# A change to a kernel

A Trainium2 kernel in raw Bass. Each change is traced through the code before it is run; then its result is given, and at the end why.

## The inputs

From the reference program:

~~~python
D_MODEL = 1024
BATCH = 1
SEQ = 256
DEPTH = 2
D_MIX = D_MODEL
HEAD_DIM = 64
A_HEADS = 6
A_DIM = A_HEADS * HEAD_DIM
IDX_HEADS = 4
IDX_DIM = 64
TOPK_MAX = 256
Q_BLOCK = 128
B_HEADS = 6
B_DK = 64
B_DV = 64
B_DIM = B_HEADS * B_DV
HGRN_CHUNK = 64
C_GROUPS = 4
C_DIM = D_MIX - A_DIM - B_DIM
C_GROUP_DIM = C_DIM // C_GROUPS
C_CHUNK = 128
ROPE_THETA = 10000.0
F_DENSE = 2816
N_EXPERTS = 8
TOP_K = 2
F_EXPERT = 3584
N_DENSE = (DEPTH + 1) // 2
N_MOE = DEPTH // 2
EPS = 1e-6
IN_WIDTHS = (A_DIM, HEAD_DIM, HEAD_DIM, IDX_HEADS * IDX_DIM, IDX_DIM, IDX_HEADS, B_HEADS * B_DK, B_HEADS * B_DK, B_HEADS * B_DV, B_HEADS * B_DV, 2 * C_DIM)
IN_DIM = sum(IN_WIDTHS)
N_HEADS = 16
HEAD_DIM_2 = D_MODEL // N_HEADS
HD = N_HEADS * HEAD_DIM_2
ROT_DIM = HEAD_DIM_2 // 4
ROPE_THETA_2 = 500000.0
N_KV_GROUPS = 2
HEADS_PER_GROUP = N_HEADS // N_KV_GROUPS
CMP_LEN = 32
CMP_STRIDE = 16
CMP_HIDDEN = 256
SLC_LEN = 64
SLC_TOPK = 16
WIN = 512
D_FF = 2816
CONV_W = 3
RMS_EPS = 1e-6
def setup_inputs(seed=0):
    out = dict(first_inputs(seed))
    for name, value in second_inputs(seed + 1).items():
        if name != "x":
            out[name + "_2"] = value
    return out
def setup_inputs(seed=0):
    import zlib
    import numpy as np
    out = dict(_drawn_inputs(seed))
    spreads = {}
    factors = {'hgrn_out_norm': 5.776,
     'gmlp_vnorm_g': 6.969,
     'gmlp_vnorm_b': 5.397,
     'gmlp_b_s': 8.0,
     'a_norm_2': 4.771,
     'a_b_f_2': 2.905,
     'a_q_gain_2': 8.0,
     'a_k_gain_2': 7.431,
     'kv_norm_2': 8.0,
     'kc_pe_2': 8.0,
     'vc_pe_2': 62.87,
     'kc_gain_2': 22.422,
     'ks_gain_2': 8.0,
     'kw_gain_2': 8.0,
     'b_norm_2': 8.0,
     'b_b_gate_2': 47.689,
     'b_q_gain_2': 8.0,
     'f_norm_2': 2.732,
     'f_conv_b_2': 5.722}
    for name, (base, spread) in spreads.items():
        noise = np.random.default_rng([zlib.crc32(name.encode()), seed]).standard_normal(out[name].shape)
        drawn = base * np.exp(spread * noise) if base else spread * noise
        out[name] = __import__('jax').numpy.asarray(drawn.astype(out[name].dtype))
    for name, factor in factors.items():
        out[name] = (out[name] * factor).astype(out[name].dtype)
    return out
~~~

## The kernel

This version passes the check below. Parts that the changes do not touch are left out, as marked.

~~~python
from contextlib import ExitStack, contextmanager
import numpy as np
import concourse.bass as bass
from concourse import mybir
F32 = mybir.dt.float32
F32R = mybir.dt.float32r
I32 = mybir.dt.int32
U32 = mybir.dt.uint32
ALU = mybir.AluOpType
ACT = mybir.ActivationFunctionType
AX = mybir.AxisListType
P = 128
D = 1024
KC = D // P
T = 256
TB = T // P
HD = 64
# ... lines 18 to 22 left out
B_HEADS = 6
BD = B_HEADS * HD
# ... lines 25 to 34 left out
FG = 512
NT = FG // P
DG = 256
RAW = 6
HI = 4
SLOT = 2048
# ... lines 41 to 83 left out
    def __init__(self, parts, count, lead=0):
        self.lead = lead
        self.parts, self.nth, self.first, self.last, self._at = [], [], [], [], []
# ... lines 87 to 105 left out
class Counts:
    def __init__(self, eng):
        self.eng, self.waited, self.signalled, self.turns = eng, {}, {}, []
    def _value(self, count, sem):
        for i, rates in self.turns:
            if sem in rates:
                count = i * rates[sem] + count
        return count
    def got(self, sem, k=1):
        self.waited[sem] = self.waited.get(sem, 0) + k
        return self._value(self.waited[sem], sem)
    def sent(self, sem, k=1):
        self.signalled[sem] = self.signalled.get(sem, 0) + k
        return self._value(self.signalled[sem], sem)
    @contextmanager
    def loop(self, n, rates):
        before = (dict(self.waited), dict(self.signalled))
# ... lines 123 to 126 left out
        for now, was in zip((self.waited, self.signalled), before):
            for sem, count in list(now.items()):
                one = count - was.get(sem, 0)
                assert one in (0, rates.get(sem, 0)), (sem.name, one, rates.get(sem, 0))
                now[sem] += one * (n - 1)
def build(nc, a, consts, out):
    with ExitStack() as ctx:
        def semaphore(name):
            return ctx.enter_context(nc.semaphore(name))
# ... lines 136 to 138 left out
        class Routed:
            def __init__(self, of):
                self.picked = semaphore(f"{of}_picked")
                self.gathered = semaphore(f"{of}_gathered")
                self.xg_hi_ready = semaphore(f"{of}_xg_hi_ready")
                self.xg_ready = semaphore(f"{of}_xg_ready")
                self.back_tr = semaphore(f"{of}_back_tr")
                self.back_sb = semaphore(f"{of}_back_sb")
                self.silu_done = semaphore(f"{of}_silu_done")
                self.act_rows = semaphore(f"{of}_act_rows")
                self.act_tr = semaphore(f"{of}_act_tr")
                self.act_hi = semaphore(f"{of}_act_hi")
                self.act_cols = semaphore(f"{of}_act_cols")
                self.out_sb = semaphore(f"{of}_out_sb")
                self.scattered = semaphore(f"{of}_scattered")
                self.taken = semaphore(f"{of}_taken")
        overflow_pass, main_pass = Routed("over"), Routed("main")
        raw_full = [semaphore(f"raw_full{r}") for r in range(RAW)]
# ... lines 157 to 163 stand in the diff
        conv_free = semaphore("conv_free")
        cmp_free = semaphore("cmp_free")
        w_used = semaphore("w_used")
# ... lines 167 to 187 left out
        cond_ready = semaphore("cond_ready")
# ... lines 189 to 231 left out
        cond_cols = semaphore("cond_cols")
# ... lines 233 to 257 left out
        ld_mod = semaphore("ld_mod")
# ... lines 259 to 264 left out
        with nc.sbuf_tensor("raw", [P, RAW, SLOT], F32) as raw:
            pass
        w_lo = sb("w_lo", [P, RAW, SLOT], F32R)
        w_hi = sb("w_hi", [P, HI, SLOT], F32R)
# ... lines 269 to 274 left out
        mix = sb("mix", [P, TB, D])
# ... lines 276 to 278 left out
        arena = sb("arena", [P, 11520])
        ps = ctx.enter_context(nc.psum_tensor("ps", [P, 8, 512], F32))
        ident = const[:, C_ID:C_ID + P]
        ones = const[:, C_M01 + P:C_M01 + 2 * P]
# ... lines 283 to 287 left out
        class Cut:
            def __init__(self, t, at=0):
                self.t, self.at = t, at
            def __call__(self, size_, rows=P, **dims):
                s = self.t[0:rows, self.at:self.at + size_]
                self.at += size_
                assert self.at <= self.t.shape[1], self.at
                if dims:
                    keys = list(dims)
                    s = s.rearrange(f"p ({' '.join(keys)} rest_) -> p {' '.join(keys)} rest_", **dims)
                return s
# ... lines 299 to 328 left out
        condT = sm(8)
# ... lines 330 to 344 left out
        ar.at = a1
        h_QK = ar(1536)
        h_W = ar(1536, i=2)
# ... lines 348 to 354 stand in the diff
        h_lb = Cut(arena, a1 + 6144)(768, b=2)
        h_t3 = Cut(arena, a1 + 5376)(768, b=2)
        h_O = Cut(arena, a1)(768, b=2)
        h_sq = Cut(arena, a1 + 768)(768, b=2)
        h_sg = Cut(arena, a1 + 1536)(768, b=2)
        ar.at = a1 + 3072
# ... lines 361 to 364 left out
        ar.at = 0
# ... lines 366 to 376 left out
        ar.at = b2 + 2048
# ... lines 378 to 381 left out
        ar.at = b2
# ... lines 383 to 386 left out
        ar.at = b2
# ... lines 388 to 415 left out
        count = {"all": 0, "scored": 0, "outs": 0}
# ... lines 417 to 434 left out
        ar.at = a1
# ... lines 436 to 458 left out
        def linear_slots(w, n):
            got = []
            for f0 in range(0, n, FG):
                nf = min(FG, n - f0)
                nk = KC if nf <= FG // 2 else KC // 2
                got += [(nk, nf, rows(w, c, nk, f0, nf)) for c in range(0, KC, nk)]
            return got
        block = ctx.enter_context(nc.Block())
# ... lines 467 to 474 stand in the diff
            s["fa_out"] = linear_slots(a["a_w_out_2"][0], D)
            s["kv"] = linear_slots(a["kv_w_2"], KV_DIM)
# ... lines 477 to 479 left out
            s["nsa_in"] = linear_slots(a["b_w_in_2"][0], NSA_DIM)
            s["nsa_out"] = linear_slots(a["b_w_out_2"][0], D)
# ... lines 482 to 488 stand in the diff
        LAST = len(GROUPS) - 1
# ... lines 490 to 493 left out
        LEN, BASE = [], {}
        for name in ORDER:
            BASE[name] = len(LEN)
            if name in SL:
                LEN += [nk * nf for nk, nf, _ in SL[name]]
            elif name in ("over", "moe"):
                LEN += [SLOT] * MOE_SLOTS
# ... lines 501 to 519 stand in the diff
                for g in range(N_GROUPS):
                    load(rows(wg, 0, KC, g * DG, DG), KC, DG)
                    load(rows(wu, 0, KC, g * DG, DG), KC, DG)
                    if g:
                        down(g - 1)
                down(N_GROUPS - 1)
# ... lines 526 to 537 left out
            for name in ORDER:
# ... lines 539 to 543 left out
                elif name == "over":
                    sp.wait_ge(overflow_known, 1)
                    more_than_128 = sp.value_load(overflow[0:1, 0:1], min_val=0, max_val=1)
                    with sp.If(more_than_128 > 0):
# ... lines 548 to 554 stand in the diff
                elif name == "moe":
                    experts()
                else:
# ... lines 558 to 564 stand in the diff
        @block.gpsimd
        def _(pool):
            counts = Counts(pool)
            got, sent = counts.got, counts.sent
            def load(dst, src, sem, **how):
                pool.dma_start(dst, src, **how).then_inc(sem, 16)
            load(const[:, :], consts, ld_const)
            load(X[:, :, :], a["x"][0].rearrange("(b p) n -> p b n", p=P), ld_x)
            load(cond_rows, a["c"][0].rearrange("(k p) -> k p", p=P), ld_first)
            load(posi[:, 0:2], a["positions"][0].rearrange("(b p) -> p b", p=P), ld_first,
                 allow_slow_non_contiguous=True)
            load(router, a["moe_w_router"][0].rearrange("(c p) e -> p c e", p=P), ld_first)
# ... lines 577 to 589 stand in the diff
                    gain_row(a["g_norm_mix"][l])
                if l:
                    pool.wait_ge(lp_free, got(lp_free))
# ... lines 593 to 606 stand in the diff
                load(dst, a[name][0].partition_broadcast(P), ld_lp)
            for dst, name in ((ksg, "ks_gain_2"), (kwg, "kw_gain_2"), (kcg, "kc_gain_2")):
                load(dst, a[name].partition_broadcast(P), ld_lp)
            load(bgate, a["b_b_gate_2"][0].partition_broadcast(P), ld_lp)
# ... lines 611 to 631 left out
        def _(act):
            counts = Counts(act)
            got, sent = counts.got, counts.sent
# ... lines 635 to 642 stand in the diff
                n[0] += 1
            def upto(k):
                while n[0] <= min(k, stop[0] - 1):
                    split()
            def linear(name):
                upto(BASE[name] + len(SL[name]) - 1 + HI - 1)
            def experts(to, base):
                def silu(i, k):
                    act.wait_ge(w_used, k + 1)
                    if i:
                        act.wait_ge(to.act_rows, got(to.act_rows))
                    act.activation(e_gate, ps[:, 0, :], ACT.Silu).then_inc(to.silu_done, 1)
                def act_high():
                    act.wait_ge(to.act_tr, got(to.act_tr))
                    act.activation(aT_hi[:, :, 0:P], ps[:, 2, :].rearrange("p (j t) -> p j t", j=NT),
                                   ACT.Copy).then_inc(to.act_hi, 1)
                def gathered_high(e):
                    x0 = e % 2 * P
                    act.wait_ge(to.gathered, got(to.gathered))
                    for k in range(2):
                        act.activation(xT_hi[:, 4 * k:4 * k + 4, x0:x0 + P],
                                       ps[:, 6 + k, :].rearrange("p (c t) -> p c t", c=4),
                                       ACT.Copy).then_inc(to.xg_hi_ready, 1)
                def back_columns():
                    act.wait_ge(to.back_tr, got(to.back_tr))
                    act.activation(backT, ps[:, 3, 0:T], ACT.Copy).then_inc(to.back_sb, 1)
                def expert_rows(k):
                    act.wait_ge(w_used, k + 1)
                    act.activation(e_out.rearrange("p (k n) -> p k n", k=2), ps[:, 4:6, :],
                                   ACT.Copy).then_inc(to.out_sb, 1)
                upto(base + 1)
                gathered_high(0)
                for i, (e, g) in enumerate(GROUPS):
# ... lines 676 to 683 left out
                    if g == 4:
                        upto(k + 5 + HI - 1)
                        back_columns()
                        if e + 1 < N_EXPERTS:
# ... lines 688 to 693 stand in the diff
            def to_columns(first=0, bank=0):
                for k in range(first // 2, 4):
                    c = max(first, 2 * k)
                    act.wait_ge(tr_psum, got(tr_psum))
                    act.activation(xT_hi[:, c:2 * k + 2, :],
                                   ps[:, bank + k, :].rearrange("p (k t) -> p k t", k=2)[:, c - 2 * k:2, :],
                                   ACT.Copy).then_inc(xT_hi_ready, 1)
            def square_sums(src):
                for b in range(TB):
                    act.activation(H[:, b, :], src[:, b, :], ACT.Square, accum_out=sumsq[:, b:b + 1]).then_inc(sumsq_ready, 1)
# ... lines 704 to 707 left out
            def norm():
                act.wait_ge(x_ready, got(x_ready))
                square_sums(X)
                root(rstd)
                to_columns()
            def attend(at, bufs, Ts, places_of, heads=()):
# ... lines 714 to 723 left out
                def copies(i):
# ... lines 725 to 728 left out
                    if kind == "heads":
                        dst, last_use = next(heads)
# ... lines 731 to 759 left out
            def dense(name, conv):
                for g in range(N_GROUPS):
                    k = BASE[name] + gate_slot(g)
                    upto(k + 1 + HI - 1)
                    h = g % 2 * 512
                    if conv:
                        act.wait_ge(conv_done, got(conv_done))
                        gate = cgate[:, h:h + 512]
                    else:
                        act.wait_ge(w_used, k + 1)
                        gate = ps[:, g % 2 * 2, :]
                    act.activation(act_g[:, h:h + 512], gate, ACT.Silu).then_inc(silu_done, 1)
                    if g >= 2:
                        act.wait_ge(w_used, BASE[name] + gate_slot(g - 1) + 3)
                    act.wait_ge(act_prod, got(act_prod))
                    act.activation(aT_hi[:, h // T:h // T + 2, :], act_f[:, h:h + 512].rearrange("p (j t) -> p j t", j=2),
                                   ACT.Copy).then_inc(act_hi, 1)
                upto(BASE[name] + 3 * N_GROUPS - 1 + HI - 1)
# ... lines 778 to 784 left out
            rotary_sines()
            def cond_columns():
# ... lines 787 to 795 stand in the diff
                attend(dsa[l], att_bufs, att_T, dsa_places)
                if l:
# ... lines 798 to 815 left out
                act.activation(h_kk, z[:, :, BF:BF + BD], ACT.Sigmoid, scale=-1.0).then_inc(kk_sig, 1)
                act.wait_ge(rec_tr, got(rec_tr))
                act.activation(h_QK, ps[:, 5:8, :].rearrange("p k n -> p (k n)"), ACT.Copy).then_inc(rec_cols, 1)
# ... lines 819 to 824 left out
                act.activation(h_sg, z[:, :, BG:BG + BD], ACT.Silu).then_inc(gate_silu, 1)
# ... lines 826 to 828 left out
                act.wait_ge(ws_tr, got(ws_tr))
                act.activation(wsT.rearrange("p g n -> p (g n)"), ps[:, 0, :], ACT.Copy).then_inc(ws_sb, 1)
# ... lines 831 to 842 stand in the diff
                        act.activation(ew[:, 1:2], ew[:, 0:1], ACT.Exp).then_inc(gate_exp, 1)
                    act.wait_ge(overflow_known, 1)
                    more_than_128 = act.value_load(overflow[0:1, 0:1], min_val=0, max_val=1)
                    stop[0] = BASE["moe"]
                    with act.If(more_than_128 > 0):
                        experts(overflow_pass, BASE["over"])
                    with act.Else():
                        act.wait_ge(w_hi_ready, ROUTED)
                        act.sem_inc(w_hi_ready, MOE_SLOTS)
                        act.wait_ge(w_hi_ready, ROUTED + MOE_SLOTS)
# ... lines 853 to 895 left out
            act.activation(zn[:, :, D:NSA_DIM], zn[:, :, D:NSA_DIM], ACT.Sigmoid).then_inc(gates_sig, 1)
            linear("kc")
            root(stat_a)
            for i in range(2):
                act.wait_ge(w_used, BASE["kc"] + 2 * i + 2)
                act.activation(hid[i], ps[0:2 * N_CMP, (6, 4)[i], 0:256], ACT.Gelu_apprx_tanh).then_inc(hid_sb, 1)
            for i in range(2):
                act.wait_ge(hid_tr, got(hid_tr))
                act.activation(hidT[i], ps[:, (7, 5)[i], 0:64].rearrange("p (c n) -> p c n", c=2)[:, :, 0:2 * N_CMP],
                               ACT.Copy).then_inc(hid_cols, 1)
# ... lines 906 to 908 left out
            act.activation(kcT[:, :, 0:N_CMP], ps[:, 1, 0:32].rearrange("p (g n) -> p g n", g=2)[:, :, 0:N_CMP],
                           ACT.Copy).then_inc(kc_sb, 1)
# ... lines 911 to 914 left out
        def _(pe):
# ... lines 916 to 918 left out
            def slot(nk):
# ... lines 920 to 927 stand in the diff
                return pe.matmul(out_, ll, rh, start=False, stop=stop)
            def linear(name, blocks=TB, cond=False, between={}):
                f = gi = 0
                slots = SL[name]
                i = 0
                while i < len(slots):
                    nk, nf, _ = slots[i]
                    per = KC // nk
                    if gi >= 2:
                        pe.wait_ge(lin_evac, got(lin_evac))
                    for part in range(per):
                        hi, lo = slot(nk)
                        for k in range(nk):
                            c = part * nk + k
                            for b in range(blocks):
                                if cond:
                                    xh, xl = (x[:, c // 2, c % 2 * P:c % 2 * P + P] for x in (xT_hi, xT_lo))
                                else:
                                    xh, xl = (x[:, c, b * P:(b + 1) * P] for x in (xT_hi, xT_lo))
                                last = three(ps[:, 2 * (gi % 2) + b, 0:nf], xh, xl, hi[:, k, :], lo[:, k, :],
                                             c == 0, c == KC - 1)
                        last.then_inc(w_used, 1)
                    if gi in between:
                        between[gi]()
                    i += per
                    gi += 1
                got(lin_evac, min(2, gi))
# ... lines 955 to 963 left out
            def attend(at, bufs, Ts, ops):
# ... lines 965 to 1022 left out
                for k in range(n + 4):
                    if at.lead <= k - 3 < n:
                        transposed(k - 3)
                    if k < n and at.parts[k][0] != "heads":
                        scores(k)
# ... lines 1028 to 1034 stand in the diff
                        for c in range(KC):
                            last = three(ps[:, g % 2 * 2 + m, j * T:(j + 1) * T], hi[:, c, j * P:(j + 1) * P],
                                         lo[:, c, j * P:(j + 1) * P], xT_hi[:, c, :], xT_lo[:, c, :],
                                         c == 0, c == KC - 1)
                    last.then_inc(w_used, 1)
                def down(g):
                    pe.wait_ge(act_ready, got(act_ready))
                    hi, lo = slot(2)
                    for k in range(2):
                        j = g % 2 * 2 + k
                        for b in range(TB):
                            for half in range(2):
                                last = three(ps[:, 4 + 2 * b + half, :], aT_hi[:, j, b * P:(b + 1) * P],
                                             aT_lo[:, j, b * P:(b + 1) * P], hi[:, k, half * 512:(half + 1) * 512],
                                             lo[:, k, half * 512:(half + 1) * 512], g == 0 and k == 0,
                                             g == N_GROUPS - 1 and k == 1)
                    last.then_inc(w_used, 1)
                for g in range(N_GROUPS):
                    for m in range(2):
# ... lines 1054 to 1059 stand in the diff
                    x0 = e % 2 * P
                    hi, lo = slot(4)
                    for k in range(4):
                        c = 4 * part + k
                        last = three(ps[:, bank, :], xT_hi[:, c, x0:x0 + P], xT_lo[:, c, x0:x0 + P], hi[:, k, :],
                                     lo[:, k, :], c == 0, c == KC - 1)
                    last.then_inc(w_used, 1)
                def hidden_columns():
                    pe.wait_ge(to.act_rows, got(to.act_rows))
                    for j in range(NT):
                        last = pe.transpose(ps[:, 2, j * P:(j + 1) * P], e_act[:, j * P:(j + 1) * P], ident)
                    last.then_inc(to.act_tr, 1)
                def down(g):
                    pe.wait_ge(to.act_cols, got(to.act_cols))
                    for part in range(2):
# ... lines 1075 to 1082 left out
                        last.then_inc(w_used, 1)
# ... lines 1084 to 1095 left out
                def scatter(e, b):
# ... lines 1097 to 1104 left out
                    last.then_inc(to.scattered, 1)
                pe.wait_ge(to.picked, got(to.picked))
                gather(0)
                for i, (e, g) in enumerate(GROUPS):
                    if g == 0:
                        pe.wait_ge(to.xg_ready, got(to.xg_ready, 2))
                    if i:
                        pe.wait_ge(to.silu_done, got(to.silu_done))
# ... lines 1113 to 1124 left out
                    if g == 4:
                        pe.wait_ge(to.picked, got(to.picked))
                        back_columns()
# ... lines 1128 to 1133 stand in the diff
                pe.wait_ge(to.taken, 2 * N_EXPERTS)
            pe.wait_ge(ld_const, 16)
# ... lines 1136 to 1143 stand in the diff
                pe.wait_ge(heads_ready, got(heads_ready))
                for i, col in enumerate([AQ, AQ + P, AQ + 2 * P, None, IQ, IQ + P, None]):
                    for b in range(TB):
                        x = k_twice[:, i // 4, b].rearrange("p s d -> p (s d)") if col is None else z[:, b, col:col + P]
# ... lines 1148 to 1179 left out
                def products(level):
                    W = h_W[:, level % 2, :]
                    bank = 4 + 2 * (level % 2)
# ... lines 1183 to 1224 left out
                for b in range(TB):
                    for g in range(C_GROUPS):
                        c = CU + C_DIM + g * HD
                        last = pe.matmul(ps[:, 2 + b, g * HD:(g + 1) * HD], wsT[:, g, :], z[:, b, c:c + HD],
# ... lines 1229 to 1240 stand in the diff
                            for x in (xT_hi, xT_lo):
                                last = pe.matmul(ps[:, 4, b * 8:b * 8 + 8], x[:, c, b * P:(b + 1) * P].bitcast(F32),
                                                 router[:, c, :], start=c == 0 and x is xT_hi,
# ... lines 1244 to 1251 left out
                    pe.matmul(ps[:, 5, 16:24], ones, chosen[:, 1, :], start=False, stop=True).then_inc(places, 1)
# ... lines 1253 to 1256 left out
                    with pe.Else():
                        pe.wait_ge(w_used, ROUTED)
                        pe.sem_inc(w_used, MOE_SLOTS)
                        pe.wait_ge(w_used, ROUTED + MOE_SLOTS)
# ... lines 1261 to 1364 left out
        def _(dve):
# ... lines 1366 to 1368 left out
            stop = [ROUTED]
# ... lines 1370 to 1376 stand in the diff
                while n[0] <= min(k, stop[0] - 1):
                    split()
            def step(ins):
                ins.then_inc(dve_step, 1)
                dve.wait_ge(dve_step, sent(dve_step))
# ... lines 1382 to 1390 left out
            def linear(name, evac, between={}):
                f = gi = i = 0
                slots = SL[name]
                while i < len(slots):
                    nk, nf, _ = slots[i]
                    per = KC // nk
                    upto(BASE[name] + i + per - 1 + 2)
                    dve.wait_ge(w_used, BASE[name] + i + per)
                    evac(gi, 2 * (gi % 2), f, nf)
                    if gi in between:
                        between[gi]()
                    f += nf
                    i += per
                    gi += 1
# ... lines 1405 to 1411 left out
            def inv_root(o, x, width, overlapped=None):
# ... lines 1413 to 1415 left out
                if overlapped:
# ... lines 1417 to 1429 stand in the diff
                    stt(H[:, b, :], X[:, b, :], rstd[:, b:b + 1], scale, ALU.mult, ALU.mult)
                    if adaptive:
# ... lines 1432 to 1437 stand in the diff
                    step(dve.tensor_copy(z[:, 0, f:f + nf], ps[:, bank, 0:nf]))
                    dve.tensor_copy(z[:, 1, f:f + nf], ps[:, bank + 1, 0:nf]).then_inc(lin_evac, 1)
                    dve.wait_ge(lin_evac, sent(lin_evac))
                return evac
            def into_residual(gate):
                def evac(gi, bank, f, nf):
                    for b in range(TB):
# ... lines 1445 to 1447 left out
                        else:
                            tt(X[:, b, f:f + nf], X[:, b, f:f + nf], ps[:, bank + b, 0:nf], ALU.add)
                    beat().then_inc(lin_evac, 1)
                    dve.wait_ge(lin_evac, sent(lin_evac))
# ... lines 1452 to 1459 stand in the diff
                dve.wait_ge(cond_cols, sent(cond_cols))
                mods[0] += 16
                dve.wait_ge(ld_mod, mods[0])
                flat = arena[:, 0:3 * D]
                def evac(gi, bank, f, nf):
                    dve.tensor_tensor(flat[:, f:f + nf], flat[:, f:f + nf], ps[:, bank, 0:nf], ALU.add).then_inc(lin_evac, 1)
                    dve.wait_ge(lin_evac, sent(lin_evac))
                linear(name, evac)
            def beat():
                return dve.tensor_copy(tick[:, 1:2], tick[:, 0:1])
# ... lines 1470 to 1492 left out
            def attend(at, bufs, places_of, ops):
# ... lines 1494 to 1509 left out
                def scaled(i):
# ... lines 1511 to 1513 left out
                    total, inverse = rowsum[:, s % 4, 0:nh], rinv[:, s % 4, 0:nh]
# ... lines 1515 to 1550 left out
            def dense(name, conv):
                for g in range(N_GROUPS):
                    k = BASE[name] + gate_slot(g)
                    h = g % 2 * 512
                    cols = slice(h, h + 512)
                    upto(k + 2)
                    up = ps[:, g % 2 * 2 + 1, :]
                    if conv:
                        for m, dst in ((0, cgate), (1, cval)):
                            dve.wait_ge(w_used, k + m + 1)
                            for j in range(2):
                                c = m * 22 + 2 * g + j
                                w = [convT[:, t * 44 + c:t * 44 + c + 1] for t in range(4)]
                                last = taps(dst[:, h + j * T:h + (j + 1) * T],
                                            ps[:, g % 2 * 2 + m, j * T:(j + 1) * T], w)
                                if j == 0 or m == 1:
                                    step(last)
                                else:
                                    last.then_inc(conv_done, 1)
                            if m == 0:
                                upto(k + 1 + 2)
                        up = cval[:, cols]
                    else:
                        upto(k + 1 + 2)
                        dve.wait_ge(w_used, k + 2)
                    dve.wait_ge(silu_done, got(silu_done))
                    dve.tensor_tensor(act_f[:, cols], act_g[:, cols], up, ALU.mult).then_inc(act_prod, 1)
                    dve.wait_ge(act_hi, got(act_hi))
                    dve.tensor_tensor(aT_lo[:, h // T:h // T + 2, :], act_f[:, cols].rearrange("p (j t) -> p j t", j=2),
                                      aT_hi[:, h // T:h // T + 2, :].bitcast(F32), ALU.subtract).then_inc(act_ready, 1)
                upto(BASE[name] + 3 * N_GROUPS - 1 + 2)
                dve.wait_ge(w_used, BASE[name] + 3 * N_GROUPS)
# ... lines 1583 to 1664 left out
                angles(posf[:, b:b + 1], const[:, C_INV1:C_INV1 + 32], 32, sin1[:, b, :], cos1[:, b, :])
            beat().then_inc(angles_ready, 1)
# ... lines 1667 to 1680 stand in the diff
                    for c0, nh in ((AQ, 7), (IQ, 5)):
                        rope(z[:, b, c0:c0 + nh * HD].rearrange("p (h d) -> p h d", h=nh), nh, 32,
# ... lines 1683 to 1687 left out
                for b in range(TB):
# ... lines 1689 to 1696 left out
                    if b == 0:
                        beat().then_inc(idx_taken, 1)
# ... lines 1699 to 1761 left out
                def place_level(level):
# ... lines 1763 to 1771 left out
                    for a_ in range(2):
                        dst = halves(h_A[:, 768 * a_:768 * a_ + 768], level)[1].rearrange("p (u n) m -> p u n m", u=6)
# ... lines 1774 to 1797 left out
                dve.tensor_tensor(ws, ws, const[:, C_M01:C_M01 + P].unsqueeze(1).to_broadcast([P, 4, P]), ALU.mult).then_inc(ws_masked, 1)
# ... lines 1799 to 1810 left out
                dve.tensor_tensor(V, V, vn_b.unsqueeze(1).to_broadcast([P, TB, C_DIM]), ALU.add).then_inc(v_normed, 1)
# ... lines 1812 to 1817 left out
                dve.tensor_tensor(mix[:, :, 2 * BD:D], g_t, z[:, :, CU:CU + C_DIM], ALU.mult).then_inc(rows_ready, 1)
                dve.wait_ge(rows_ready, sent(rows_ready))
                beat().then_inc(lp_free, 1)
                dve.wait_ge(lp_free, sent(lp_free))
# ... lines 1822 to 1834 stand in the diff
                    dve.wait_ge(router_logits, got(router_logits))
                    step(dve.tensor_copy(logits.rearrange("p b e -> p (b e)"), ps[:, 4, 0:16]))
# ... lines 1837 to 1852 left out
                    beat().then_inc(chosen_places, 1)
# ... lines 1854 to 1868 left out
                    with dve.Else():
                        for sem, total, more in ((w_lo_ready, ROUTED, MOE_SLOTS), (dve_step, made, added)):
                            dve.wait_ge(sem, total)
                            dve.sem_inc(sem, more)
# ... lines 1873 to 1882 stand in the diff
            dve.wait_ge(x_ready, sent(x_ready))
            dve.wait_ge(sumsq_ready, got(sumsq_ready, 2))
# ... lines 1885 to 1889 left out
            beat().then_inc(gain_free, 1)
# ... lines 1891 to 1899 left out
            beat().then_inc(angles_ready, 1)
            dve.wait_ge(angles_ready, sent(angles_ready))
            beat().then_inc(x_ready, 1)
# ... lines 1903 to 1997 left out
            def blocks():
                dve.wait_ge(raw_sb, got(raw_sb, 4))
                for i in range(2):
                    for side in range(2):
                        part = slice(side * HD, (side + 1) * HD)
                        src = rawT[i][part, :].rearrange("p (g n l s) -> p s l g n", g=2, l=8, s=2)[:, side]
# ... lines 2004 to 2087 left out
~~~

## The check

Each version is built for the chip and then run in the instruction-level simulator with its race detector on. The run must end, and the outputs must be finite and agree with the reference within bounds. A version can fail by a data race, a semaphore race, a deadlock, NaN or inf, wrong values, a read of memory that it has not written, or a refusal by the build. The simulator fills memory that was never written with NaN and refuses most reads of bytes that still belong to an earlier tile.

## Change 1, to the kernel above

~~~diff
--- before.py
+++ after.py
@@ -157,7 +157,13 @@
         w_lo_ready = semaphore("w_lo_ready")
         result = semaphore("result")
         gain_free = semaphore("gain_free")
-        mod_free = semaphore("mod_free")
+        shift_free = semaphore("shift_free")
+        gate_free = semaphore("gate_free")
+        ada_used = semaphore("ada_used")
+        ada_out = semaphore("ada_out")
+        ada_rows = semaphore("ada_rows")
+        pool_step = semaphore("pool_step")
+        ld_bias = semaphore("ld_bias")
         lp_free = semaphore("lp_free")
         lb_free = semaphore("lb_free")
         ws_free = semaphore("ws_free")
@@ -348,7 +354,7 @@
         ar.at = a1 + 6144
         h_A = ar(1536)
         h_AX = ar(768)
-        h_LF = Cut(arena)(768, b=2)
+        h_LF = mix[:, :, 0:BD]
         h_t1 = Cut(arena, a1 + 3072)(768, b=2)
         h_t2 = Cut(arena, a1 + 3840)(768, b=2)
         h_kk = Cut(arena, a1 + 4608)(768, b=2)
@@ -467,8 +473,8 @@
         def linears():
             s = {}
             for l in range(2):
-                for half in range(2):
-                    s[f"ada{l}{half}"] = linear_slots(a["w_ada"][l, :, half * 3 * D:(half + 1) * 3 * D], 3 * D)
+                if l == 0:
+                    s["ada00"] = linear_slots(a["w_ada"][0, :, 0:2 * D], 2 * D)
                 s[f"in{l}"] = linear_slots(a["w_in"][l], IN_DIM)
                 s[f"out{l}"] = linear_slots(a["w_out"][l], D)
             s["fa_in"] = linear_slots(a["a_w_in_2"][0], FA_DIM)
@@ -482,7 +488,7 @@
             return s
         SL = linears()
         N_GROUPS = F_DENSE // DG
-        ORDER = ["ada00", "in0", "out0", "ada01", "ffn0", "ada10", "in1", "out1", "ada11", "over", "moe",
+        ORDER = ["ada00", "in0", "out0", "ffn0", "in1", "out1", "over", "moe",
                  "fa_in", "fa_out", "conv0", "kv", "nsa_in", "kc", "vc", "nsa_out", "conv1"]
         E_GROUPS = F_EXPERT // FG
         GROUPS = [(e, g) for e in range(N_EXPERTS) for g in range(E_GROUPS)]
@@ -501,19 +507,56 @@
             else:
                 LEN += [SLOT] * (3 * N_GROUPS)
         ROUTED = BASE["over"]
+        AFTER, PARTS = {}, {}
+        pool_slots = []
+        def part(name, l, half, gate, after):
+            c0 = half * 3 * D + (2 * D if gate else 0)
+            slots = linear_slots(a["w_ada"][l, :, c0:c0 + (D if gate else 2 * D)], D if gate else 2 * D)
+            PARTS[name] = len(pool_slots), len(slots)
+            for slot_, k in zip(slots, after):
+                AFTER.setdefault(k, []).append(len(pool_slots))
+                pool_slots.append(slot_)
+        for l in range(2):
+            k = BASE[f"in{l}"]
+            part(f"gate{l}0", l, 0, True, range(k + 1, k + 9, 2))
+            part(f"shift{l}1", l, 1, False, [k + 11] * 8)
+            if l == 0:
+                k = BASE["ffn0"]
+                part("gate01", 0, 1, True, range(k + 1, k + 9, 2))
+                part("shift10", 1, 0, False, range(k + 9, k + 25, 2))
+            else:
+                part("gate11", 1, 1, True, [BASE["out1"] + 3] * 4)
+        RING, RING_POOL, OWNER = [], [], []
+        for k in range(len(LEN)):
+            RING.append(len(OWNER))
+            OWNER.append((w_used, k + 1))
+            for j in AFTER.get(k, ()):
+                RING_POOL.append(len(OWNER))
+                OWNER.append((ada_used, j + 1))
+        def filled(n):
+            return raw_full[n % RAW], 16 * (n // RAW + 1)
         @block.sync
         def _(sp):
             counts = Counts(sp)
             got, sent = counts.got, counts.sent
             n = 0
-            def load(src, nk, nf):
+            def fill(src, nk, nf):
                 nonlocal n
                 r = n % RAW
                 if n >= RAW:
-                    sp.wait_ge(w_used, n - RAW + 1)
+                    user, used = OWNER[n - RAW]
+                    sp.wait_ge(user, used)
                 dst = raw[:, r, 0:nk * nf].rearrange("p (k f) -> p k f", k=nk)
                 sp.dma_start(dst, src).then_inc(raw_full[r], 16)
                 n += 1
+            k = 0
+            def load(src, nk, nf):
+                nonlocal k
+                fill(src, nk, nf)
+                for j in AFTER.get(k, ()):
+                    nk, nf, src = pool_slots[j]
+                    fill(src, nk, nf)
+                k += 1
             def dense(wg, wu, wd):
                 def down(g):
                     load(rows(wd, 2 * g, 2, 0, D), 2, D)
@@ -548,7 +591,7 @@
                         experts()
                     with sp.Else():
                         for r, sem in enumerate(raw_full):
-                            total = 16 * ((ROUTED - 1 - r) // RAW + 1)
+                            total = 16 * ((RING[ROUTED] - 1 - r) // RAW + 1)
                             sp.wait_ge(sem, total)
                             sp.sem_inc(sem, 16 * MOE_SLOTS // RAW)
                             sp.wait_ge(sem, total + 16 * MOE_SLOTS // RAW)
@@ -558,7 +601,7 @@
                     l = int(name[-1])
                     w = a["f_w_up_2"][l]
                     dense(w[:, 0:F_DENSE], w[:, F_DENSE:2 * F_DENSE], a["f_w_down_2"][l])
-            assert n == len(LEN)
+            assert n == len(OWNER) and k == len(LEN)
             sp.wait_ge(result, got(result))
             sp.dma_start(out[0].rearrange("(b p) n -> p b n", p=P), X[:, :, :]).then_inc(stored, 16)
             sp.wait_ge(stored, 16)
@@ -577,13 +620,33 @@
             def gain_row(src):
                 pool.wait_ge(gain_free, got(gain_free))
                 load(gain, src.partition_broadcast(P), ld_gain)
-            def ada_bias(l, half):
-                if (l, half) != (0, 0):
-                    pool.wait_ge(mod_free, got(mod_free))
-                load(arena[:, 0:3 * D], a["b_ada"][l, half * 3 * D:(half + 1) * 3 * D].partition_broadcast(P),
-                     ld_mod)
+            load(arena[:, 0:2 * D], a["b_ada"][0, 0:2 * D].partition_broadcast(P), ld_mod)
+            def step(ins):
+                ins.then_inc(pool_step, 1)
+                pool.wait_ge(pool_step, sent(pool_step))
+            def weighted_sums(name, l, half, at, width, free=None):
+                if free is not None:
+                    pool.wait_ge(free, got(free))
+                dst = arena[:, at:at + width]
+                c0 = half * 3 * D + at
+                step(pool.memset(dst, 0.0))
+                load(dst[0:1, :], a["b_ada"][l:l + 1, c0:c0 + width], ld_bias)
+                pool.wait_ge(ld_bias, got(ld_bias, 16))
+                first, count = PARTS[name]
+                for i in range(count):
+                    n = RING_POOL[first + i]
+                    sem, total = filled(n)
+                    pool.wait_ge(sem, total)
+                    w = raw[:, n % RAW, :].rearrange("p (k f) -> p k f", k=4)
+                    o = dst[:, i // 2 * FG:i // 2 * FG + FG]
+                    c = condT[:, i % 2 * 4:i % 2 * 4 + 4]
+                    step(pool.tensor_tensor(w, w, c.unsqueeze(2).to_broadcast([P, 4, FG]), ALU.mult))
+                    step(pool.tensor_tensor(w[:, 0:2, :], w[:, 0:2, :], w[:, 2:4, :], ALU.add))
+                    step(pool.tensor_tensor(o, o, w[:, 0, :], ALU.add))
+                    ins = pool.tensor_tensor(o, o, w[:, 1, :], ALU.add)
+                    ins.then_inc(ada_used, 1)
+                    pool.wait_ge(ada_used, sent(ada_used))
             for l in range(2):
-                ada_bias(l, 0)
                 if l == 0:
                     load(gain, a["g_norm_mix"][l].partition_broadcast(P), ld_gain)
                 else:
@@ -593,14 +656,20 @@
                 load(onorm, a["hgrn_out_norm"][l].partition_broadcast(P), ld_lp)
                 load(vn_g, a["gmlp_vnorm_g"][l].partition_broadcast(P), ld_lp)
                 load(vn_b, a["gmlp_vnorm_b"][l].partition_broadcast(P), ld_lp)
+                if l == 0:
+                    pool.wait_ge(cond_ready, got(cond_ready))
+                weighted_sums(f"gate{l}0", l, 0, 2 * D, D, gate_free if l else None)
+                weighted_sums(f"shift{l}1", l, 1, 0, 2 * D, shift_free)
                 if l:
                     pool.wait_ge(lb_free, got(lb_free))
                     load(lb_rows, a["hgrn_lb_logits"].partition_broadcast(P), ld_lb)
                 pool.wait_ge(ws_free, got(ws_free))
                 load(ws, a["gmlp_w_s"][l].rearrange("g t s -> t g s"), ld_ws)
                 load(bs_rows, a["gmlp_b_s"][l], ld_ws)
-                ada_bias(l, 1)
                 gain_row(a["g_norm_ffn"][l])
+                weighted_sums(f"gate{l}1", l, 1, 2 * D, D, gate_free)
+                if l == 0:
+                    weighted_sums("shift10", 1, 0, 0, 2 * D, shift_free)
             gain_row(a["g_final"])
             pool.wait_ge(lp_free, got(lp_free))
             for dst, name in ((qg, "a_q_gain_2"), (kg, "a_k_gain_2"), (bf_b, "a_b_f_2")):
@@ -635,8 +704,9 @@
             n, stop = [0], [ROUTED]
             def split():
                 k = n[0]
-                r = k % RAW
-                act.wait_ge(raw_full[r], got(raw_full[r], 16))
+                r = RING[k] % RAW
+                sem, total = filled(RING[k])
+                act.wait_ge(sem, total)
                 if k >= HI:
                     act.wait_ge(w_used, k - HI + 1)
                 act.activation(w_hi[:, k % HI, 0:LEN[k]], raw[:, r, 0:LEN[k]], ACT.Copy).then_inc(w_hi_ready, 1)
@@ -688,6 +758,8 @@
                             gathered_high(e + 1)
                 upto(base + first_slot(len(GROUPS) - 1) + 5 + HI - 1)
                 act_high()
+                if to is main_pass:
+                    conditioned(2 * D, (0, 1))
                 k = base + MOE_SLOTS - 1
                 upto(k + HI - 1)
                 expert_rows(k)
@@ -787,9 +859,14 @@
                 act.wait_ge(cond_ready, got(cond_ready))
                 act.activation(xT_hi[:, 0:4, :].rearrange("p a (b m) -> p (a b) m", b=2),
                                          condT.unsqueeze(2).to_broadcast([P, KC, P]), ACT.Copy).then_inc(cond_hi, 1)
+            def conditioned(at, banks):
+                for i, bank in enumerate(banks):
+                    act.wait_ge(ada_out, got(ada_out))
+                    act.activation(arena[:, at + i * FG:at + i * FG + FG], ps[:, bank, :], ACT.Copy).then_inc(ada_rows, 1)
             for l in range(2):
-                cond_columns()
-                linear(f"ada{l}0")
+                if l == 0:
+                    cond_columns()
+                    linear("ada00")
                 norm()
                 linear(f"in{l}")
                 copy_heads(headsT.rearrange("p n t -> p (n t)"), [(0, 512), (1, 512), (2, 512), (3, 256)], P)
@@ -831,12 +908,14 @@
                 act.activation(bsT, ps[:, 1, 0:4], ACT.Copy).then_inc(ws_sb, 1)
                 root(stat_b[:, 0:2])
                 to_columns(3)
+                conditioned(2 * D, (4, 5))
                 linear(f"out{l}")
-                cond_columns()
-                linear(f"ada{l}1")
+                conditioned(0, (6, 7, 4, 5))
                 norm()
                 if l == 0:
                     dense("ffn0", False)
+                    conditioned(2 * D, (2, 3))
+                    conditioned(0, (0, 1, 2, 3))
                 else:
                     for b in range(TB):
                         act.wait_ge(gate_diff, got(gate_diff))
@@ -920,8 +999,8 @@
                 k = n[0]
                 pe.wait_ge(w_lo_ready, got(w_lo_ready))
                 n[0] += 1
-                return [w[:, k % of, 0:LEN[k]].rearrange("p (k f) -> p k f", k=nk)
-                        for w, of in ((w_hi, HI), (w_lo, RAW))]
+                return [w[:, at, 0:LEN[k]].rearrange("p (k f) -> p k f", k=nk)
+                        for w, at in ((w_hi, k % HI), (w_lo, RING[k] % RAW))]
             def three(out_, lh, ll, rh, rl, start, stop):
                 pe.matmul(out_, lh, rh, start=start, stop=False)
                 pe.matmul(out_, lh, rl, start=False, stop=False)
@@ -1028,7 +1107,15 @@
                     if 0 <= k - 4 < n and at.parts[k - 4][0] != "heads":
                         sums(k - 4)
                 pe.wait_ge(att_taken, at.outs(n - 1))
-            def dense():
+            def conditioned(name, at, banks):
+                first, count = PARTS[name]
+                pe.wait_ge(ada_used, first + count)
+                pe.wait_ge(ada_rows, got(ada_rows, 0))
+                for i, bank in enumerate(banks):
+                    pe.matmul(ps[:, bank, :], ones, arena[:, at + i * FG:at + i * FG + FG],
+                              start=True, stop=True).then_inc(ada_out, 1)
+                got(ada_rows, len(banks))
+            def dense(ahead_of_last=None):
                 def hidden(g, m):
                     hi, lo = slot(KC)
                     for j in range(2):
@@ -1054,6 +1141,8 @@
                         hidden(g, m)
                     if g:
                         down(g - 1)
+                if ahead_of_last:
+                    ahead_of_last()
                 down(N_GROUPS - 1)
             def experts(to):
                 def rows_slot(e, bank, part):
@@ -1128,6 +1217,8 @@
                         if e + 1 < N_EXPERTS:
                             gather(e + 1)
                 hidden_columns()
+                if to is main_pass:
+                    conditioned("gate11", 2 * D, (0, 1))
                 down(E_GROUPS - 1)
                 for b in range(TB):
                     scatter(N_EXPERTS - 1, b)
@@ -1136,8 +1227,9 @@
             pe.wait_ge(cond_silu, got(cond_silu))
             pe.transpose(ps[:, 7, 0:KC], cond_rows, ident[0:KC, 0:KC]).then_inc(cond_tr, 1)
             for l in range(2):
-                pe.wait_ge(cond_cols, got(cond_cols))
-                linear(f"ada{l}0", 1, True)
+                if l == 0:
+                    pe.wait_ge(cond_cols, got(cond_cols))
+                    linear("ada00", 1, True)
                 to_columns(H)
                 linear(f"in{l}")
                 z = zrows(IN_DIM)
@@ -1229,12 +1321,13 @@
                                          start=True, stop=True)
                 last.then_inc(spatial, 1)
                 to_columns(mix, 3)
+                conditioned(f"gate{l}0", 2 * D, (4, 5))
                 linear(f"out{l}")
-                pe.wait_ge(cond_cols, got(cond_cols))
-                linear(f"ada{l}1", 1, True)
+                conditioned(f"shift{l}1", 0, (6, 7, 4, 5))
                 to_columns(H)
                 if l == 0:
-                    dense()
+                    dense(lambda: conditioned("gate01", 2 * D, (2, 3)))
+                    conditioned("shift10", 0, (0, 1, 2, 3))
                 else:
                     for b in range(TB):
                         for c in range(KC):
@@ -1370,7 +1463,8 @@
             def split():
                 k = n[0]
                 dve.wait_ge(w_hi_ready, got(w_hi_ready))
-                dve.tensor_tensor(w_lo[:, k % RAW, 0:LEN[k]], raw[:, k % RAW, 0:LEN[k]],
+                r = RING[k] % RAW
+                dve.tensor_tensor(w_lo[:, r, 0:LEN[k]], raw[:, r, 0:LEN[k]],
                                   w_hi[:, k % HI, 0:LEN[k]].bitcast(F32), ALU.subtract).then_inc(w_lo_ready, 1)
                 n[0] += 1
             def upto(k):
@@ -1417,13 +1511,15 @@
                     overlapped()
                 dve.wait_ge(root_out, got(root_out))
             gains = [0]
-            def norm(adaptive):
+            def norm(adaptive, conditioned=0):
                 dve.wait_ge(sumsq_ready, got(sumsq_ready, 2))
                 gains[0] += 16
                 dve.wait_ge(ld_gain, gains[0])
                 inv_root(rstd, sumsq, D)
                 scale = gain
                 if adaptive:
+                    if conditioned:
+                        dve.wait_ge(ada_rows, got(ada_rows, conditioned))
                     stt(mod[:, 1, :], mod[:, 1, :], 1.0, gain, ALU.add, ALU.mult)
                     scale = mod[:, 1, :]
                 for b in range(TB):
@@ -1432,6 +1528,9 @@
                         tt(H[:, b, :], H[:, b, :], mod[:, 0, :], ALU.add)
                 beat().then_inc(rows_ready, 1)
                 dve.wait_ge(rows_ready, sent(rows_ready))
+                if adaptive:
+                    beat().then_inc(shift_free, 1)
+                    dve.wait_ge(shift_free, sent(shift_free))
                 to_columns()
             def into_rows(z):
                 def evac(gi, bank, f, nf):
@@ -1452,8 +1551,6 @@
                 return evac
             mods = [0]
             def ada(name):
-                beat().then_inc(cond_ready, 1)
-                dve.wait_ge(cond_ready, sent(cond_ready))
                 dve.wait_ge(cond_hi, got(cond_hi))
                 cb = condT.unsqueeze(2).to_broadcast([P, KC, P])
                 dve.tensor_tensor(xT_lo[:, 0:4, :].rearrange("p a (b m) -> p (a b) m", b=2), cb, xT_hi[:, 0:4, :].rearrange("p a (b m) -> p (a b) m", b=2).bitcast(F32), ALU.subtract).then_inc(cond_cols, 1)
@@ -1667,14 +1764,16 @@
             dve.wait_ge(angles_ready, sent(angles_ready))
             dve.wait_ge(sines, got(sines, 2))
             dve.wait_ge(cond_tr, got(cond_tr))
-            step(dve.tensor_copy(condT, ps[:, 7, 0:KC]))
+            dve.tensor_copy(condT, ps[:, 7, 0:KC]).then_inc(cond_ready, 1)
+            dve.wait_ge(cond_ready, sent(cond_ready))
             dve.wait_ge(ld_x, 16)
             lp_loads = 0
             for l in range(2):
-                ada(f"ada{l}0")
+                if l == 0:
+                    ada("ada00")
                 beat().then_inc(x_ready, 1)
                 dve.wait_ge(x_ready, sent(x_ready))
-                norm(True)
+                norm(True, 4 if l else 0)
                 z = zrows(IN_DIM)
                 linear(f"in{l}", into_rows(zrows(IN_DIM)))
                 for b in range(TB):
@@ -1822,13 +1921,13 @@
                 beat().then_inc(gain_free, 1)
                 dve.wait_ge(gain_free, sent(gain_free))
                 to_columns(3)
+                dve.wait_ge(ada_rows, got(ada_rows, 2))
                 linear(f"out{l}", into_residual(True))
-                beat().then_inc(mod_free, 1)
-                dve.wait_ge(mod_free, sent(mod_free))
-                ada(f"ada{l}1")
+                beat().then_inc(gate_free, 1)
+                dve.wait_ge(gate_free, sent(gate_free))
                 beat().then_inc(x_ready, 1)
                 dve.wait_ge(x_ready, sent(x_ready))
-                norm(True)
+                norm(True, 4)
                 if l == 0:
                     dense("ffn0", False)
                 else:
@@ -1873,10 +1972,11 @@
                             dve.wait_ge(sem, total + more)
                     stop[0] = len(LEN)
                     experts(main_pass, BASE["moe"])
+                dve.wait_ge(ada_rows, got(ada_rows, 2))
                 add_gated(sums if l == 0 else lambda b: acc[:, b, :].rearrange("p (k n) -> p k n", k=2))
                 if l == 0:
-                    beat().then_inc(mod_free, 1)
-                    dve.wait_ge(mod_free, sent(mod_free))
+                    beat().then_inc(gate_free, 1)
+                    dve.wait_ge(gate_free, sent(gate_free))
                 beat().then_inc(gain_free, 1)
                 dve.wait_ge(gain_free, sent(gain_free))
             beat().then_inc(x_ready, 1)
~~~

### Trace

1. Hunks, in order.
   - Semaphores: `mod_free` goes. `shift_free`, `gate_free`, `ada_used`, `ada_out`, `ada_rows`, `pool_step` and `ld_bias` arrive.
   - `h_LF` moves from arena offset 0 to `mix[:, :, 0:BD]`.
   - `SL` keeps only `ada00`, at width 2*D. `ORDER` loses three ada entries.
   - `AFTER`, `PARTS`, `RING`, `RING_POOL` and `OWNER` interleave Pool slots into the six raw slots. The `sp` fill waits on `OWNER[n - RAW]`, and the `sp` Else uses `RING[ROUTED]`.
   - Pool gains `weighted_sums`, which works in raw and in arena 0:3072.
   - ACT, PE and DVE index raw/w_lo by `RING[k] % RAW`.
   - PE `conditioned` writes banks 4,5 / 6,7,4,5 / 2,3 / 0..3 / 0,1. ACT copies them back to the arena.
   - DVE waits on `ada_rows` and sends `shift_free` and `gate_free`. `cond_ready` is now sent once.

2. Slot counts. IN_DIM is 2884: five blocks of 512 and one of 324, at nk=4, give 12 slots, so `k + 11` is the last slot of in. A width of D gives 4 slots and 2*D gives 8. Hence gate00 holds Pool slots 0..3, shift01 4..11, gate01 12..15, shift10 16..23, gate10 24..27, shift11 28..35 and gate11 36..39. Pool calls `weighted_sums` in that same order, so `first + count` is the right `ada_used` total for each.

3. Arithmetic of one part. Does trip i use the right rows? Slot i covers column block i//2 and row chunks 4*(i%2) onward, matching `c = condT[:, i % 2 * 4:...]`. The product is [P,4,512]; two folds and two adds go into `o`. Rows 1..127 start from memset 0 and row 0 from the bias; `ones` sums the partitions into every row. The bias start `half*3D + at` is 2D for gate00 and 3D for shift01, as wanted. All operands are SBUF, so GpSimd may take them. The Trainium skill's GPSIMD page says consecutive Pool instructions are no barrier between the Q7 cores; every one here waits on `pool_step` or `ada_used` anyway.

4. Free counts. `shift_free` reaches 1..4 at the four adaptive norms; shift01, shift10 and shift11 wait for 1, 2 and 3. `gate_free` is sent after out0, after ffn0 and after out1; gate01, gate10 and gate11 wait for 1, 2 and 3. `cond_ready` is sent once and waited for once by each of Pool and ACT. These agree.

5. `ada_rows`. ACT produces 2,4,2,4,2,4,2. DVE consumes out0 2, norm 4, residual 2, norm 4, out1 2, norm 4, residual 2: totals 2,6,8,12,14,18,20 on both sides. PE's `got(ada_rows, 0)` waits for all earlier copies, so the reuse of banks 4,5 by shift01 and of 2,3 by shift10 follows ACT's reads.

6. PSUM in the dense tail. Group 9 used banks 2,3, and `down(9)` waited for its `act_ready`, so gate01 in 2,3 comes after those reads. Group 10 used banks 0,1; shift10 writes them after `down(10)`, which waits for `act_ready`. In the main experts, `hidden_columns` waits for `act_rows` before gate11 writes 0,1. No bank is taken early.

7. Can the ring block? shift01 puts 8 slots in a row after in0's last, more than six. Besides its bias, its fills (behind in0's and Pool's own slots) and Pool's earlier work, it waits for `shift_free` 1, sent before in0, so Pool drains it without needing any later slot. ACT's prefetch after ffn0 reaches in1+2, needing one gate10 slot issued but not consumed. gate10 waits for `gate_free` 2, which depends only on ffn0. No cycle shows.

8. `h_LF` in `mix[:, :, 0:BD]`: does attention output live there? `to_columns(mix, 3)` transposes only chunks 3..7, so columns 0:384 are not read there. The attention's own accesses are in left-out lines and stay undecided. The shape [P,2,384] fits.

9. Raw and w_lo. `raw` is closed before w_lo is allocated and has the same size, so w_lo appears to reuse its bytes, and both now index with `RING[k] % RAW`. A normal fill waits for `w_used` or `ada_used` of position n-6, which frees the bytes in both roles.

10. The conditional. Does that rule survive skipping the overflow pass? gate11 is placed by `[BASE["out1"] + 3] * 4`, after out1's last slot. With R = `RING[ROUTED]`, its ring positions are R-4..R-1. If overflow runs, positions R+2..R+5 wait for `ada_used` 37..40. If not, sp executes only the Else: per r it waits for raw_full's total, adds 16*MOE_SLOTS/6, and waits again. Those waits say the gate11 weights have landed, not that Pool is done with them.

11. First moe loads in that case. MOE_SLOTS is 8*7*6 = 336, so they are positions R+336 onward. 336 is a multiple of 6, so R+338..R+341 take the physical slots of R-4..R-1. Their owners are R+332..R+335, over slots whose condition is `w_used`. PE's Else meets it at once: `pe.wait_ge(w_used, ROUTED)` then `pe.sem_inc(w_used, MOE_SLOTS)`. sp's only waits for gate11's `ada_used` sit inside the branch not taken.

12. Is gate11 ordered some other way? The Else follows `overflow_known`, after DVE's second norm. That norm needs `ada_rows` of shift11 and the gain; Pool calls `gain_row(a["g_norm_ffn"][l])` before `weighted_sums("gate11")`, so the gain's arrival orders nothing after it. PE first waits for gate11's `ada_used` in `conditioned("gate11", ...)`, after the last expert's `hidden_columns`; DVE waits for its `ada_rows` later still. Pool's next item is `gain_row(a["g_final"])`, so no later Pool work feeds routing. Nothing orders the moe DMAs into raw after Pool's in-place multiplies and reads there.

13. Does the run take the Else? Routing is 256 tokens, two of eight experts, mean 64 per expert; the flag needs more than 128 for some expert. That looks the rarer case, though the adaptive shift, common to all tokens, could skew the router. The values cannot be formed here. With overflow taken, step 10's waits hold.

14. Weighing. Arithmetic, counts, banks and ring progress agree. The one finding is the raw slots of gate11, overwritten by the first moe weights when the overflow pass is skipped; a race detector should report it even if timing spares the values. The forecast is a data race, with doubt about the branch taken and the hidden lines around `h_LF`.

Verdict before the run: it fails with a data race (chance of passing: 27 in 100).

### Result

The version failed with a data race.

~~~text
RaceCondition: Single-core race (core 0)
WRITE(raw) without proper synchronization with prior op READ(raw) which is Pool instruction #187, but this WRITE is only synchronized with Pool instructions through #178. The current op is SDMA packets on HWDGE queue of SP (qSPDynamicHW) engines 0,1,2,3,4,5,6,7,8,9,10,11,12,13,14,15 (#115 on engine 0).
Prior Instruction I-2243 :  PL TensorTensor wait:S[pool_step]>=117 out=[dt.float32@arena_set+2048:[[11520, 128], [1, 512]]] in=[dt.float32@arena_set+2048:[[11520, 128], [1, 512]], dt.float32@raw_set+2048:[[12288, 128], [1, 512]]] op=AluOpType.add  update:S[pool_step]++1
Current Instruction I-981 :  SP DMACopy wait:S[w_used]>=406 out=[dt.float32@raw_set+2048:[[12288, 128], [512, 4], [1, 512]]] in=[dt.float32@in_moe_w_up_set:[[3584, 128], [458752, 4], [1, 512]]] queue=qSPDynamicHW mode=Copy oob_is_err=True cce_op=AluOpType.bypass single_packet=False ant_dge_precooked=True  update:S[raw_full1]+=16
~~~

## Trying a fix

Steps 10 to 12 found this. I-2243, waiting for `pool_step` 117, reads gate11's first weights at ring position 109, slot 1; I-981, behind `w_used` 406, refills slot 1 from position 451. The Else needs sp to wait for all of Pool's `ada_used`.

~~~diff
--- before.py
+++ after.py
@@ -591,4 +591,5 @@
                         experts()
                     with sp.Else():
+                        sp.wait_ge(ada_used, len(pool_slots))
                         for r, sem in enumerate(raw_full):
                             total = 16 * ((RING[ROUTED] - 1 - r) // RAW + 1)
~~~

All 40 Pool slots finish before sp leaves the Else, so slots 1 to 4 are free for the first moe loads. Pool's gate11 needs only `gate_free` 3 and fills already issued, so the wait cannot close a cycle, and no `ada_used` increment follows it. The overflow branch keeps its own waits. What remains is a fault hidden behind this one, in the main experts or the later layers, whose lines are partly left out. Chance of passing: 83 in 100.

The patched version passed the check.

The run confirms that holding sp in the Else until Pool's last `ada_used` cures the fault in the simulator; the patched version was not run on a chip. It adds a little more order than the fault needs: the first two MoE fills take slots 5 and 0, yet wait too. "needs only `gate_free` 3" is too narrow: Pool's preceding `gain_row` also waits for `gain_free`, which DVE sends before `gate_free` 3, so the added wait still closes no cycle.

## Why change 1 failed

The rule is the message's: a DMA's write needs synchronization with another engine's prior read of the same bytes. Before the change every raw slot was counted in `w_used`, so PE's wait for ROUTED ahead of its `sem_inc` covered them all; Pool's slots are counted in `ada_used`, for which nothing on the Else path waited before the first MoE loads. The Trainium skill's page "Trainium Architecture — The Big Picture" calls unsynced concurrent access to the same memory a real hazard, so on a chip Pool could read expert weights (not run).

The trace in hindsight. The forecast was right, and by the right cause. Step 10 found it by asking whether the ring's rule survives the skipped pass; steps 11 and 12 followed it to the MoE loads. The message's numbers fit the 336 that step 11 computed, although the definition of `MOE_SLOTS` is left out.

Step 7's "depends only on ffn0" is too narrow: `gate_free` 2 is sent after `add_gated`, ahead of which DVE waits for `ada_rows`, hence for gate01's Pool sums. No cycle follows.

Step 3's "two folds" is a miscount: each slot has one multiply, one fold of two chunks onto two, and two adds into `o`. Its conclusion stands.

Step 13 left the branch open; the reported race supports the Else, since the overflow branch has the `ada_used` waits. Step 8 rested on left-out lines; the patched version, which keeps `h_LF` in `mix`, passed.

To carry over. When a second engine's slots are interleaved into a buffer ring, check each conditional that skips fills: the first load of each slot after it must still be ordered after that slot's last user, since a load-completion semaphore does not show that the reader finished.
